# A change to a kernel

A Trainium2 kernel in Tile for eight cores. Each change is traced through the code before it is run; then its result is given, and at the end why.

## The inputs

From the reference program:

~~~python
D_MODEL = 1024
BATCH = 1
SEQ = 512
DEPTH = 1
N_META = 16
N_HEADS = 8
N_KV_HEADS = 2
HEAD_DIM = 128
Q_PER_KV = N_HEADS // N_KV_HEADS
ATTN_WIDTH = N_HEADS * HEAD_DIM
KV_WIDTH = N_KV_HEADS * HEAD_DIM
WINDOW = 128
BLOCK = 128
LRU_WIDTH = D_MODEL
LRU_BLOCKS = 8
LRU_BLOCK_DIM = LRU_WIDTH // LRU_BLOCKS
CONV_WIDTH = 4
LRU_C = 8.0
N_GROUPS = 4
EXPERTS_PER_GROUP = 4
N_EXPERTS = N_GROUPS * EXPERTS_PER_GROUP
TOP_K = 2
EXPERT_FF = 512
N_BRANCHES = 2
IN_WIDTH = ATTN_WIDTH + 2 * KV_WIDTH + 2 * LRU_WIDTH + N_BRANCHES * D_MODEL
IN_SPLITS = (ATTN_WIDTH, ATTN_WIDTH + KV_WIDTH, ATTN_WIDTH + 2 * KV_WIDTH,
             ATTN_WIDTH + 2 * KV_WIDTH + LRU_WIDTH, ATTN_WIDTH + 2 * KV_WIDTH + 2 * LRU_WIDTH)
EPS = 1e-6
NEG_INF = -1e30
kernel_name = 'hybrid_rglru_swa_hmoe_encoder_block'
~~~

The reference program's inputs, by name, type and shape, before any split over the cores:

~~~text
x: bfloat16 [1, 512, 1024]
meta_tokens: bfloat16 [16, 1024]
norm_mix_g: bfloat16 [1, 1024]
w_in: bfloat16 [1, 1024, 5632]
conv_w: bfloat16 [1, 4, 1024]
conv_b: bfloat16 [1, 1024]
lru_w_a: bfloat16 [1, 2, 8, 128, 128]
lru_b_a: bfloat16 [1, 2, 1024]
lru_w_x: bfloat16 [1, 2, 8, 128, 128]
lru_b_x: bfloat16 [1, 2, 1024]
lru_lambda: bfloat16 [1, 2, 1024]
attn_sink: bfloat16 [1, 8]
w_attn_branch: bfloat16 [1, 1024, 1024]
w_rec_branch: bfloat16 [1, 1024, 1024]
w_out: bfloat16 [1, 1024, 1024]
norm_ffn_g: bfloat16 [1, 1024]
w_group: bfloat16 [1, 1024, 4]
b_group: bfloat16 [1, 4]
w_router: bfloat16 [1, 1024, 16]
b_router: bfloat16 [1, 16]
moe_w_gate: bfloat16 [1, 16, 1024, 512]
moe_w_up: bfloat16 [1, 16, 1024, 512]
moe_w_down: bfloat16 [1, 16, 512, 1024]
final_norm_g: bfloat16 [1024]
~~~

## The kernel

This version passes the check below. Parts that the changes do not touch are left out, as marked.

~~~python
import numpy as np
from concourse import mybir
import concourse.bass as bass
from concourse.libnrt import PhysicalAddress
from concourse.replica_groups import get_dma_mask_from_physical, logical_to_physical_core_id
FP = mybir.dt.float32
BF = mybir.dt.bfloat16
AF = mybir.ActivationFunctionType
OP = mybir.AluOpType
AX = mybir.AxisListType
CORES = ("core_a", "core_b", "hbm")
NCORE = 8
D = 1024
KT = 8
T = 528
META = 16
REAL = 512
OWN = 64
EPS = 1e-6
NF = 12
def input_shard_spec():
    return {
# ... lines 23 to 34 left out
def _const_table():
    p = np.arange(128)
    tri = (p[:, None] < p[None, :]).astype(np.float64)
    sel = (p[:, None] % 16 == np.arange(16)[None, :]).astype(np.float64)
    tab = np.concatenate([tri, sel], axis=1)
    import ml_dtypes
    return tab.astype(ml_dtypes.bfloat16)
def kernel(tc, ins, outs):
# ... lines 43 to 56 left out
    ):
        def S(shape, dt, name, tag=None, bufs=None):
            if tag is None:
                return sb.tile(shape, dt, name=name)
            return sb.tile(shape, dt, name=name, tag=tag, bufs=bufs)
        def F(shape, dt, name):
            return S(shape, dt, name, tag="f", bufs=NF)
        def P1(shape, dt=FP):
            return ps1.tile(shape, dt, name="bank")
        def P2():
            return ps2.tile([128, 2, 512], FP, name="bank2")
# ... lines 68 to 81 left out
        ) as cc:
            def send(dst, src, sem, **pattern):
                inc = cc.remote_dma_broadcast_einops(dst[:], src[:], remote_sem=sem, **pattern)
                cc.wait_inc(sem, inc, acquire=[dst[:]])
            TO_OWNER = "R (S b) a f -> S (R b) a f"
            def send_cols(dst, src, sem):
                send(dst.rearrange("p r c t -> p r (c t)"), src.rearrange("p r c t -> p r (c t)"), sem,
                     rearrange="R p S f -> S p R f")
# ... lines 90 to 95 left out
            def xhalf(h):
                nc.sync.dma_start(out=xall[:, :, h * 512:(h + 1) * 512],
                                  in_=x[0, :, h * 512:(h + 1) * 512].rearrange("(i p) f -> p i f", p=128))
# ... lines 99 to 103 left out
            def wcols(name, col):
                t = S([128, KT, 128], BF, name, name, 1)
                nc.sync.dma_start(
                    out=t[:], in_=w_in[0, :, bass.ds(col, 128)].rearrange("(k p) n -> p k n", p=128))
                return t
# ... lines 109 to 124 left out
            def wfull(name, src, after=None):
                t = S([128, KT, D], BF, name, "big", 3)
                if after is not None:
                    nc.vector.tensor_copy(t[0:1, 0, 0:1], after)
                nc.sync.dma_start(out=t[:], in_=src[0, :, :].rearrange("(k p) n -> p k n", p=128))
                return t
# ... lines 131 to 133 left out
            sinkb = S([128, 1], BF, "sinkb")
            wr = S([128, KT, 20], BF, "wr")
            bb = S([OWN, 20], BF, "bb")
            nc.sync.dma_start(out=ct[:], in_=const_dram[:, :])
            nc.sync.dma_start(out=wr[:, :, 0:4], in_=ins["w_group"][0, :, :].rearrange("(k p) n -> p k n", p=128))
            nc.sync.dma_start(out=wr[:, :, 4:20], in_=ins["w_router"][0, :, :].rearrange("(k p) n -> p k n", p=128))
            nc.sync.dma_start(out=bb[:, 0:4], in_=ins["b_group"][0:1, :].broadcast_to([OWN, 4]))
            nc.sync.dma_start(out=bb[:, 4:20], in_=ins["b_router"][0:1, :].broadcast_to([OWN, 16]))
            hres = S([OWN, D], BF, "hres")
            for a in range(4):
                nc.sync.dma_start(out=hres[16 * a:16 * a + 16, :], in_=x[0, bass.ds(pid * 16 + a * 128, 16), :])
            def wpart(t, src, ks, after=None):
                if after is not None:
                    nc.vector.tensor_copy(t[0:1, ks.start, 0:1], after)
                nc.sync.dma_start(out=t[:, ks, :], in_=src.rearrange("(k p) n -> p k n", p=128)[:, ks, :])
            Wr = S([128, KT, D], BF, "Wr", "big", 3)
            wpart(Wr, ins["w_rec_branch"][0, :, :], slice(0, 2))
            PE_, ACT_, DVE_, POOL_ = (mybir.EngineType.PE, mybir.EngineType.Activation, mybir.EngineType.DVE,
                                      mybir.EngineType.Pool)
            def warm(n, lhsT, rhs):
                pw = P1([128, 512])
                for _ in range(n):
                    nc.tensor.matmul(pw[:lhsT.shape[-1], :], lhsT, rhs, start=True, stop=True)
            def halves(ap):
                return ap.rearrange("p (j n) -> p j n", j=2)
            with tc.manual_schedule(engines={PE_, ACT_, DVE_, POOL_}):
# ... lines 160 to 230 left out
                def half(i, h):
                    return xall[:, i, h * 512:(h + 1) * 512]
                def sq_act(i, h):
                    nc.scalar.activation(junk[:, 0:512], half(i, h), AF.Square, accum_out=ss[:, h, i:i + 1])
                def sq_dve(i, h):
                    nc.vector.scalar_tensor_tensor(junk2[:, 0:512], half(i, h), 1.0, half(i, h), op0=OP.mult, op1=OP.mult,
                                                   accum_out=ss[:, h, i:i + 1])
                pts = {}
                def trans(k):
                    pts[k] = P1([128, 512], BF)
                    for i in range(4):
                        nc.tensor.transpose(pts[k][:, i * 128:(i + 1) * 128], xt[i][:, k * 128:(k + 1) * 128], ident)
                def split(k):
                    split_h(k)
                    split_l(k)
                def split_h(k):
                    nc.scalar.activation(nh[k][:, META:T], pts[k][:], AF.Identity, scale=gT[:, k:k + 1])
                def split_l(k):
                    nc.vector.scalar_tensor_tensor(nl[k][:, META:T], pts[k][:], gT[:, k:k + 1], nh[k][:, META:T],
                                                   op0=OP.mult, op1=OP.subtract)
                def mm_x(k):
                    for src in (nh, nl):
                        for j in range(2):
                            nc.tensor.matmul(zx[:, j, 0:264], w_xr[:, k, :], src[k][:, j * 264:(j + 1) * 264],
                                             start=(k == 0 and src is nh), stop=(k == KT - 1 and src is nl))
                def own_copy(kk):
                    for c in range(2):
                        nc.gpsimd.tensor_copy(nown[:, c, kk, 0:128], nhl[:, c, kk, bass.ds(j_p * 128 + META, 128)])
# ... lines 259 to 273 left out
                split(1)
                nc.scalar.copy(nhl[:, 0, :, 0:META], gm[:])
                nc.vector.tensor_tensor(nhl[:, 1, :, 0:META], gm[:], nhl[:, 0, :, 0:META], op=OP.subtract)
                split(2)
# ... lines 278 to 286 left out
                pms = P1([128, 128])
                nc.tensor.matmul(pms[:META, 0:1], sel8[:], msum[:], start=True, stop=True)
                nc.vector.tensor_copy(ss[:META, 0, 4:5], pms[:META, 0:1])
                nc.vector.tensor_scalar(rinv[:], ss[:, 0, :], 1.0 / D, EPS, op0=OP.mult, op1=OP.add)
# ... lines 291 to 303 left out
                split_h(7)
                nc.scalar.copy(rhl[:, :, 0], rinv[:, 0:5])
                mm_x(4)
                nc.vector.tensor_tensor(rhl[:, :, 1], rinv[:, 0:5], rhl[:, :, 0], op=OP.subtract)
                mm_x(5)
                prt = P1([128, 128], BF)
                nc.tensor.transpose(prt[:10, :], rhl[:].rearrange("p i c -> p (i c)"), ident)
                nc.scalar.copy(rinvT[:], prt[:10, :])
                split_l(7)
                rj = S([128, 1], FP, "rj")
# ... lines 314 to 316 left out
                for i in range(4):
                    nc.tensor.matmul(pr[:, 0, i * 128:(i + 1) * 128], hot[:, i, :], rinvT[:], start=True, stop=True)
                nc.tensor.matmul(pr[:, 1, 0:META], hot[:, 4, :], rinvT[:, 0:META], start=True, stop=True)
                nc.scalar.copy(Rr[:, META:T], pr[:, 0, :])
                nc.vector.tensor_copy(Rr[:, 0:META], pr[:, 1, 0:META])
                own_copy(slice(7, 8))
# ... lines 323 to 337 left out
                for i in range(4):
                    st = S([128, 401], FP, f"st{i}", "st", 4)
                    W_ = (min(3, i + 1) - max(0, i - 1) + 1) * 128 + META
# ... lines 341 to 351 left out
                def kc(f):
                    for k in range(KT):
                        for c in range(2):
                            f(k, c, (k, c) == (0, 0), (k, c) == (KT - 1, 1))
# ... lines 356 to 362 left out
                def mm_q(ks):
                    for k in ks:
                        for src in (nh, nl):
                            nc.tensor.matmul(zq[:], w_q[:, k, :], src[k][:, META:T],
                                             start=(k == 0 and src is nh), stop=(k == KT - 1 and src is nl))
                mm_q(range(0, 5))
                nc.vector.tensor_tensor(halves(xrp[:, 2:2 + T]), zx[:, :, 0:264], halves(Rr[:]), op=OP.mult)
# ... lines 370 to 383 left out
                nc.vector.tensor_tensor(k32[:, 0:128], pk[:, 0:128], Rr[:, bass.ds(j_v * 128 + META, 128)], op=OP.mult)
                nc.scalar.copy(xch[:], xc[:])
                nc.scalar.activation(skv[:, 2, :], pv[:, 0:128], AF.Identity, scale=rj[:])
                nc.vector.tensor_copy(skv[:, 0, :], k32[:, 0:128])
# ... lines 388 to 396 left out
                for g in range(4):
                    pg = P2()
                    for src in (xch, xcl):
                        for j in range(2):
                            nc.tensor.matmul(pg[:, j, 0:264], lw[:, g, :], src[:, j * 264:(j + 1) * 264],
                                             start=src is xch, stop=src is xcl)
                    t = F([128, T], FP, f"tau{g}")
                    bcol = (g // 2) if g % 2 == 0 else 2 + g // 2
# ... lines 405 to 431 left out
                def mm_y(ks):
                    for k in ks:
                        for src in (nh, nl):
                            nc.tensor.matmul(zy[:], w_yr[:, k, :], src[k][:, META:T],
                                             start=(k == 0 and src is nh), stop=(k == KT - 1 and src is nl))
                mm_y(range(0, 6))
                pvm = ps2.tile([META, 2, 128], BF, name="bank2")
# ... lines 439 to 471 left out
                def by_owner(ap):
                    return ap.rearrange("p (a s b) -> p s a b", s=8, b=16)
                def owners(t, c, a0=0, a1=4):
                    return t[:, :, c, 16 * a0:16 * a1].rearrange("p s (a b) -> p s a b", b=16)
# ... lines 476 to 478 left out
                def scores(i):
# ... lines 480 to 492 left out
                    W_ = nk + META
                    bs = 0 if i == 3 else 16 + boff
                    nc.vector.scalar_tensor_tensor(st[:, 0:W_], ps[:, 0:W_], scale, bias[:, bs:bs + W_],
                                                   op0=OP.mult, op1=OP.add)
                    mx = S([128, 4], FP, f"mx{i}")
                    nc.vector.tensor_reduce(mx[:, 0:1], st[:, 0:W_ + 1], axis=AX.X, op=OP.max)
                    nc.vector.tensor_scalar(mx[:, 1:2], mx[:, 0:1], -1.0, None, op0=OP.mult)
                    nc.scalar.activation(st[:, 0:W_ + 1], st[:, 0:W_ + 1], AF.Exp, bias=mx[:, 1:2], accum_out=mx[:, 2:3])
                    segs = [(ko + s * 128, 128) for s in range(nb_)] + [(mo, META)]
                    return st, mx, segs, b0, nb_
                def recip(i):
                    mx = pend[i][1]
                    nc.vector.reciprocal(mx[:, 3:4], mx[:, 2:3])
                def scale_p(i, st, mx, segs, b0, nb_):
                    W_ = nb_ * 128 + META
                    nc.scalar.activation(st[:, 0:W_], st[:, 0:W_], AF.Identity, scale=mx[:, 3:4])
                def probs(i, st, mx, segs, b0, nb_):
                    pT = P1([128, 4, 128])
                    Ph = S([128, 4, 128], BF, f"Ph{i}", "Ph", 2)
                    Pl = S([128, 4, 128], BF, f"Pl{i}", "Pl", 2)
                    for si, (so, sn) in enumerate(segs):
                        nc.tensor.transpose(pT[:sn, si, :], st[:, so:so + sn], idf[:])
                    nc.scalar.copy(Ph[:, 0:nb_, :], pT[:, 0:nb_, :])
                    nc.scalar.copy(Ph[:META, nb_, :], pT[:META, nb_, :])
                    nc.vector.tensor_tensor(Pl[:, 0:nb_, :], pT[:, 0:nb_, :], Ph[:, 0:nb_, :], op=OP.subtract)
                    nc.vector.tensor_tensor(Pl[:META, nb_, :], pT[:META, nb_, :], Ph[:META, nb_, :], op=OP.subtract)
                    return Ph, Pl
                def weigh(i, PP, st, mx, segs, b0, nb_):
                    if i % 2 == 0:
                        po_t[i // 2] = P1([128, 256])
                    po = po_t[i // 2][:, (i % 2) * 128:(i % 2) * 128 + 128]
                    nseg = len(segs)
                    full = [(n, si) for n in range(3) for si in range(nseg - 1)] + [(n, nseg - 1) for n in range(3)]
                    for n, si in full:
                        cp, cv = combos[n]
                        so, sn = segs[si]
                        vv = (vm[:, 0, :], vm[:, 1, :]) if si == nseg - 1 else (kv[:, b0 + si, 2, :], kv[:, b0 + si, 3, :])
                        nc.tensor.matmul(po, vv[cv], PP[cp][:sn, si, :], start=(n, si) == full[0], stop=(n, si) == full[-1])
                def attn_out(n):
                    src = by_owner(po_t[n][:])
                    h_, l_ = owners(sA, 0, 2 * n, 2 * n + 2), owners(sA, 1, 2 * n, 2 * n + 2)
                    nc.scalar.copy(h_, src)
                    nc.vector.tensor_tensor(l_, src, h_, op=OP.subtract)
                sG = S([128, 8, 2, 64], FP, "sG", "sg", 1)
                zg = []
                def gate(c, ks):
                    if not zg:
                        zg.append(P2())
                    for k in ks:
                        for src in (nh, nl):
                            nc.tensor.matmul(zg[0][:, c, :], w_g[:, k, c, :], src[k][:, META:T],
                                             start=(k == 0 and src is nh), stop=(k == KT - 1 and src is nl))
                zr = [F([128, REAL], FP, f"zr{c}") for c in range(2)]
                def gate_r(c):
                    nc.vector.tensor_tensor(zr[c][:], zg[0][:, c, :], Rr[:, META:T], op=OP.mult)
                def gate_act(c):
                    nc.scalar.activation(owners(sG, c), by_owner(zr[c][:]), AF.Tanh, scale=0.5)
                pend = [scores(0)]
                pxr = P1([128, 8, 64], BF)
                for k in range(KT):
                    nc.tensor.transpose(pxr[:, k, :], hres[:, k * 128:(k + 1) * 128], ident[:OWN, :OWN])
                xTo = S([128, 8, 64], BF, "xTo")
                nc.scalar.copy(xTo[:], pxr[:])
                mm_y(range(6, KT))
                y = F([128, REAL], FP, "y")
                nc.vector.tensor_tensor(y[:], zy[:], Rr[:, META:T], op=OP.mult)
                y2 = F([128, REAL], FP, "y2")
                nc.gpsimd.tensor_tensor(y2[:], y[:], y[:], op=OP.mult)
                nc.gpsimd.tensor_scalar(y2[:], y2[:], 0.044715, 1.0, op0=OP.mult, op1=OP.add)
                nc.gpsimd.tensor_tensor(y2[:], y2[:], y[:], op=OP.mult)
                pend.append(scores(1))
                hs = []
                def decay_in(dr, eng):
                    eng.tensor_tensor(tp_t[dr][:], tp_t[dr][:], ix_t[dr][:], op=OP.mult)
                def recur(dr):
                    a, u = a_t[dr], tp_t[dr]
                    h = F([128, T], FP, f"hd_scan{dr}")
                    if dr == 0:
                        nc.vector.tensor_tensor_scan(h[:], a[:], u[:], 0.0, op0=OP.mult, op1=OP.add)
                    else:
                        nc.vector.tensor_tensor_scan(h[:, ::-1], a[:, ::-1], u[:, ::-1], 0.0, op0=OP.mult, op1=OP.add)
                    hs.append(h)
                decay_in(0, nc.vector)
                recip(0)
                scale_p(0, *pend[0])
                pend.append(scores(2))
                recip(1)
                scale_p(1, *pend[1])
                recur(0)
                nc.scalar.activation(y2[:], y2[:], AF.Tanh, scale=0.7978845608028654)
                pend.append(scores(3))
                decay_in(1, nc.gpsimd)
                yg = F([128, REAL], FP, "yg")
                nc.gpsimd.tensor_tensor(yg[:], y2[:], y[:], op=OP.mult)
                nc.gpsimd.tensor_tensor(yg[:], yg[:], y[:], op=OP.add)
                gate(0, range(0, 4))
                recip(2)
                recur(1)
                recip(3)
                P_0 = probs(0, *pend[0])
                scale_p(2, *pend[2])
                scale_p(3, *pend[3])
                rec = F([128, REAL], FP, "rec")
                nc.vector.tensor_tensor(rec[:], hs[0][:, META:T], hs[1][:, META:T], op=OP.add)
                gate(0, range(4, KT))
                P_1 = probs(1, *pend[1])
                rg = F([128, REAL], FP, "rg")
                nc.vector.scalar_tensor_tensor(rg[:], rec[:], 0.5, yg[:], op0=OP.mult, op1=OP.mult)
                gate(1, range(0, 2))
                weigh(0, P_0, *pend[0])
                P_2 = probs(2, *pend[2])
                sB = S([128, 8, 2, 64], BF, "sB")
                nc.scalar.copy(owners(sB, 0), by_owner(rg[:]))
                nc.vector.tensor_tensor(owners(sB, 1), by_owner(rg[:]), owners(sB, 0), op=OP.subtract)
                send_cols(dB, sB[:], cc.sems[1])
                Wg = [S([128, KT, 512], BF, f"Wg{e}", tag, 1) for e, tag in ((0, "wg0"), (1, "xx"))]
                wpart(Wg[0], ins["moe_w_gate"][0, 0, :, :], slice(0, 4), sB[0:1, 7, 1, 0:1])
                wpart(Wg[0], ins["moe_w_gate"][0, 0, :, :], slice(4, 8), sB[0:1, 7, 1, 0:1])
                weigh(1, P_1, *pend[1])
                P_3 = probs(3, *pend[3])
                gate(1, range(2, 4))
                weigh(2, P_2, *pend[2])
                weigh(3, P_3, *pend[3])
                gate(1, range(4, KT))
                attn_out(0)
                attn_out(1)
                send_cols(dA, sA[:], cc.sems[0])
                wpart(Wg[1], ins["moe_w_gate"][0, 1, :, :], slice(0, 4), sA[0:1, 7, 1, 63:64])
                gate_r(0)
                gate_r(1)
                gate_act(0)
                gate_act(1)
                nc.scalar.activation(prime[:, 2:3], sG[:, 0, 1, 0:1], AF.Sqrt, bias=epsb[:], scale=0.0)
                send_cols(dG, sG[:], cc.sems[2])
                wpart(Wg[1], ins["moe_w_gate"][0, 1, :, :], slice(4, 8), sG[0:1, 7, 1, 63:64])
            def moe(name, src, k, n, tag, bufs, after=None, eng=nc.vector):
                t = S([128, 2, k, n], BF, name, tag, bufs)
                for e in range(2):
                    if after is not None:
                        eng.tensor_copy(t[0:1, e, 0, 0:1], after)
                    nc.sync.dma_start(out=t[:, e, :, :], in_=src[0, e, :, :].rearrange("(k p) n -> p k n", p=128))
                return [t[:, 0, :, :], t[:, 1, :, :]]
            HV = (slice(0, 4), slice(4, 8))
            def mm64(pp, W, hl, ms, ks, fresh=True):
                for m in ms:
                    for k in ks:
                        for c in range(2):
                            nc.tensor.matmul(pp[m // 4][:, m % 4, :], W[:, k, m * 128:(m + 1) * 128], hl[:, k, c, :],
                                             start=fresh and m % 4 == 0 and k == 0 and c == 0,
                                             stop=m % 4 == 3 and k == KT - 1 and c == 1)
            def banks64():
                return [P1([128, 4, 64]), P1([128, 4, 64])]
            def gain(j, n=OWN):
                return g23[:, j, :].rearrange("p (k o) -> p k o", o=1).broadcast_to([128, KT, n])
            with tc.manual_schedule(engines={PE_, ACT_, DVE_, POOL_}):
                pa = banks64()
                mm64(pa, Wr, dB, range(8), range(KT))
                pb = banks64()
                mm64(pb, Wa, dA, range(8), range(KT))
                m2 = F([128, 8, 64], FP, "m2")
                m1 = F([128, 8, 64], FP, "m1")
                mhl = S([128, 8, 2, 64], BF, "mhl", "w_k", 1)
                for n, hv in enumerate(HV):
                    nc.vector.scalar_tensor_tensor(m2[:, hv, :], dG[:, hv, 1, :], 1.0, pa[n][:], op0=OP.add, op1=OP.mult)
                Wu = moe("Wu", ins["moe_w_up"], KT, 512, "zz", 1, m2[0:1, 0, 0:1])
                pd = [P2()[:, 0, 0:256].rearrange("p (m c) -> p m c", m=4) for _ in HV]
                for n, hv in enumerate(HV):
                    nc.tensor.matmul(pd[n], ident2[:], xTo[:, hv, :], start=True, stop=False)
                for n, hv in enumerate(HV):
                    nc.vector.scalar_tensor_tensor(m1[:, hv, :], dG[:, hv, 0, :], 1.0, pb[n][:], op0=OP.add, op1=OP.mult)
                    nc.vector.tensor_add(m1[:, hv, :], m1[:, hv, :], m2[:, hv, :])
                    nc.scalar.copy(mhl[:, hv, 0, :], m1[:, hv, :])
                    nc.vector.tensor_tensor(mhl[:, hv, 1, :], m1[:, hv, :], mhl[:, hv, 0, :], op=OP.subtract)
                    if n == 0:
                        for m in range(8):
                            mm64(pd, Wo, mhl, (m,), range(0, 4), False)
                mm64(pd, Wo, mhl, range(0, 4), range(4, KT), False)
                mm64(pd, Wo, mhl, range(4, 8), range(4, KT), False)
                nc.gpsimd.memset(xb[0:OWN, 2:4, :], 0.0)
                u = F([128, 8, 64], FP, "un")
                uh = S([128, 8, 64], BF, "uh")
                ul = S([128, 8, 64], BF, "ul")
                nb = S([OWN, D], BF, "nb", "w_v", 1)
                sq2 = F([128, 8, 64], BF, "sq2")
                ppr = P1([128, 512])
                plg = P1([128, 512])
                def hidden(n):
                    hv = HV[n]
                    nc.vector.tensor_tensor(u[:, hv, :], pd[n], ghalf[:, hv].rearrange(
                        "p (k o) -> p k o", o=1).broadcast_to([128, 4, OWN]), op=OP.mult)
                    nc.scalar.copy(uh[:, hv, :], u[:, hv, :])
                    nc.scalar.activation(sq2[:, hv, :], pd[n], AF.Square, scale=0.5)
                def sumsq(n):
                    for k in range(4 * n, 4 * n + 4):
                        nc.tensor.matmul(ppr[:OWN, 0:1], sq2[:, k, :], onesb[:, 0:1], start=k == 0, stop=k == KT - 1)
                def turn(n):
                    ptn = P1([128, 512], BF)
                    for k in range(4):
                        nc.tensor.transpose(ptn[:OWN, k * 128:(k + 1) * 128], uh[:, 4 * n + k, :], ident)
                    return ptn
                def logits(n):
                    for k in range(4 * n, 4 * n + 4):
                        for c in (uh, ul):
                            nc.tensor.matmul(plg[:OWN, 0:20], c[:, k, :], wr[:, k, :], start=k == 0 and c is uh,
                                             stop=k == KT - 1 and c is ul)
                def low(n):
                    nc.vector.tensor_tensor(ul[:, HV[n], :], u[:, HV[n], :], uh[:, HV[n], :], op=OP.subtract)
                incs = []
                def half(n):
                    ch = slice(n * 512, n * 512 + 512)
                    incs.append(cc.remote_dma_broadcast_einops(
                        nall[:, :, ch], nb[:, ch], remote_sem=cc.sems[3],
                        repeat="R (a b) f -> S (R b) a f", sizes=dict(a=4, b=16)))
                hidden(0)
                pt0 = turn(0)
                hidden(1)
                nc.vector.tensor_copy(nb[:, 0:512], pt0[:OWN, :])
                half(0)
                low(0)
                sumsq(0)
                pt1 = turn(1)
                sumsq(1)
                low(1)
                rt = S([OWN, 2], FP, "rt")
                nc.scalar.activation(rt[:, 0:1], ppr[:OWN, 0:1], AF.Sqrt, bias=epsb[:OWN, :], scale=1.0 / D)
                nc.vector.reciprocal(rt[:, 1:2], rt[:, 0:1])
                r2 = rt[:, 1:2]
                nc.scalar.copy(nb[:, 512:1024], pt1[:OWN, :])
                logits(0)
                logits(1)
                half(1)
                cc.wait_inc(cc.sems[3], sum(incs), acquire=[nall])
                warm(8, uh[:, 7, :], Wg[1][:, 0, :])
                L_ = S([OWN, 20], FP, "L")
                nc.vector.scalar_tensor_tensor(L_[:], plg[:OWN, 0:20], r2, bb[:], op0=OP.mult, op1=OP.add)
                tk = S([OWN, 16], FP, "tk")
                BIG = 1e30
                sel1 = S([OWN, 17], FP, "sel1")
                nc.gpsimd.tensor_copy(sel1[:, 16:17], r2)
                nc.vector.tensor_reduce(tk[:, 0:1], L_[:, 0:4], axis=AX.X, op=OP.max)
                gpen = S([OWN, 4], FP, "gpen")
                nc.vector.tensor_scalar(gpen[:], L_[:, 0:4], tk[:, 0:1], -BIG, op0=OP.is_lt, op1=OP.mult)
                nc.vector.tensor_scalar(tk[:, 1:2], tk[:, 0:1], -1.0, None, op0=OP.mult)
                E1 = S([OWN, 4, 4], FP, "E1")
                nc.vector.tensor_tensor(E1[:], L_[:, 4:20].rearrange("p (g e) -> p g e", g=4),
                                        gpen[:].rearrange("p (g o) -> p g o", o=1).broadcast_to([OWN, 4, 4]), op=OP.add)
                E1f = E1[:].rearrange("p g e -> p (g e)")
                h1hl = S([128, 2, 8, 64], BF, "h1hl", "w_k", 1)
                def low_of(n):
                    nc.vector.scalar_tensor_tensor(h1hl[:, 1, HV[n]], pd[n], 0.5, h1hl[:, 0, HV[n]],
                                                   op0=OP.mult, op1=OP.subtract)
                for n, hv in enumerate(HV):
                    nc.scalar.activation(h1hl[:, 0, hv], pd[n], AF.Identity, scale=0.5)
                gexp = S([OWN, 4], FP, "gexp")
                nc.scalar.activation(gexp[:], L_[:, 0:4], AF.Exp, bias=tk[:, 1:2], accum_out=tk[:, 2:3])
                top = S([OWN, 8], FP, "top")
                nc.vector.max(out=top[:], in_=E1f)
                nc.vector.tensor_scalar(sel1[:, 0:16], E1f, top[:, 1:2], 0.5, op0=OP.is_ge, op1=OP.mult)
                send(gall, sel1, cc.sems[4], repeat="R (a b) f -> S (R b) a f", sizes=dict(a=4, b=16))
                nc.vector.tensor_tensor(tk[:, 3:4], top[:, 0:1], top[:, 1:2], op=OP.subtract)
                nc.scalar.activation(tk[:, 4:5], tk[:, 3:4], AF.Tanh, scale=0.5)
                gA1 = S([OWN, 16], FP, "gA1")
                nc.vector.scalar_tensor_tensor(gA1[:], E1f, top[:, 0:1], sel1[:, 0:16], op0=OP.is_ge, op1=OP.subtract)
                low_of(0)
                low_of(1)
                warm(3, uh[:, 6, :], Wg[1][:, 0, :])
                pyT = {}
                TQ = (slice(0, 32), slice(32, 64))
                def base(q):
                    if q == 0:
                        pyT[q] = [P2(), P2()]
                        pyT["s"] = [pyT[q][0][:, 1, :], pyT[q][1][:, 1, :]]
                        pyT[q] = [t[:, 0, 0:128].rearrange("p (m c) -> p m c", m=4) for t in pyT[q]]
                    else:
                        pyT[q] = [P1([128, 4, 32])[:], P1([128, 4, 32])[:]]
                    for n, hv in enumerate(HV):
                        for c in range(2):
                            nc.tensor.matmul(pyT[q][n], ident, h1hl[:, c, hv, TQ[q]], start=c == 0, stop=False)
                msk = S([128, 4, 2], BF, "msk")
                nc.vector.tensor_scalar(msk[:], gall[:, :, bass.ds(pid_v * 2, 2)], 0.0, None, op0=OP.is_gt)
                far = S([128, 4, 2], FP, "far")
                nc.vector.tensor_scalar(far[:], gall[:, :, bass.ds(pid_v * 2, 2)], 0.0, 10000.0, op0=OP.is_le, op1=OP.mult)
                nc.vector.reciprocal(tk[:, 5:6], tk[:, 2:3])
                gts = S([OWN, 16], FP, "gts")
                nc.vector.scalar_tensor_tensor(gA1[:], gA1[:], tk[:, 4:5], sel1[:, 0:16], op0=OP.mult, op1=OP.add)
                nc.vector.tensor_scalar(gts[:], gA1[:], tk[:, 5:6], None, op0=OP.mult)
                send(wall, gts, cc.sems[12], repeat="R (a b) f -> S (R b) a f", sizes=dict(a=4, b=16))
                gh = S([128, 4, 2], FP, "gh")
                nc.gpsimd.tensor_scalar(gh[:], wall[:, :, bass.ds(pid_p * 2, 2)], 0.5, None, op0=OP.mult)
                ppos = P1([128, 4, 2])
                for a in range(4):
                    for b in range(a + 1):
                        nc.tensor.matmul(ppos[:, a, :], tri if b == a else onesb[:], msk[:, b, :], start=b == 0, stop=b == a)
                base(0)
                warm(1, uh[:, 5, :], Wg[1][:, 0, :])
                pos = S([128, 4, 2], FP, "pos")
                nc.vector.tensor_tensor(pos[:], far[:], ppos[:], op=OP.add)
                Wd = moe("Wd", ins["moe_w_down"], 4, D, "big", 3, pos[0:1, 0, 0:1], nc.gpsimd)
            cb = S([128, 4, D], BF, "cb", "big", 3)
            cmax = S([1, 1], mybir.dt.int32, "cmax")
            def count():
                mall = S([128, 4, 16], BF, "mall")
                nc.vector.tensor_scalar(mall[:], gall[:, :, 0:16], 0.0, None, op0=OP.is_gt)
                pcn = P1([128, 512])
                for a in range(4):
                    nc.tensor.matmul(pcn[0:1, 0:16], onesb[:, 0:1], mall[:, a, :], start=a == 0, stop=a == 3)
                nc.vector.tensor_reduce(cmax[:], pcn[0:1, 0:16], axis=AX.X, op=OP.max)
            def moe_pass(n):
                tg = f"_{n}"
                ps_ = pos
                if n:
                    ps_ = S([128, 4, 2], FP, "pos" + tg)
                    nc.vector.tensor_scalar(ps_[:], pos[:], -128.0 * n, None, op0=OP.add)
                Pm = F([128, 4, 2, 128], BF, "Pm" + tg)
                Pg = F([128, 4, 2, 128], BF, "Pg" + tg)
                for e in range(2):
                    for a in range(4):
                        nc.vector.tensor_scalar(Pm[:, a, e, :], iota[:], ps_[:, a, e:e + 1], gall[:, a, 16:17],
                                                op0=OP.is_equal, op1=OP.mult)
                for e in range(2):
                    for a in range(4):
                        nc.gpsimd.tensor_scalar(Pg[:, a, e, :], iota[:], ps_[:, a, e:e + 1], gh[:, a, e:e + 1],
                                                op0=OP.is_equal, op1=OP.mult)
                XT = S([128, 2, 8, 128], BF, "XT" + tg, "sg", 1)
                for e in range(2):
                    for j in range(2):
                        px = P1([128, 4, 128])
                        for a in range(4):
                            for jj in range(4):
                                dt_ = 4 * j + jj
                                nc.tensor.matmul(px[:, jj, :], nall[:, a, dt_ * 128:(dt_ + 1) * 128],
                                                 Pm[:, a, e, :], start=a == 0 and jj == 0, stop=a == 3 and jj == 3)
                        if j == 0:
                            nc.scalar.copy(XT[:, e, 0:4, :], px[:])
                        else:
                            nc.vector.tensor_copy(XT[:, e, 4:8, :], px[:])
                if n == 0:
                    count()
                hds = []
                for e in range(2):
                    pg, pu = P1([128, 4, 128]), P1([128, 4, 128])
                    for W, dst in ((Wg[e], pg), (Wu[e], pu)):
                        for m in range(4):
                            for k in range(KT):
                                nc.tensor.matmul(dst[:, m, :], W[:, k, m * 128:(m + 1) * 128],
                                                 XT[:, e, k, :], start=k == 0, stop=k == KT - 1)
                    hd = S([128, 4, 128], BF, f"hd{e}" + tg, f"hd{e}", 1)
                    th = F([128, 4, 128], FP, f"th{e}" + tg)
                    nc.scalar.activation(th[:], pg[:], AF.Tanh, scale=0.5)
                    nc.vector.scalar_tensor_tensor(th[:], th[:], 1.0, pg[:], op0=OP.add, op1=OP.mult)
                    nc.vector.tensor_tensor(hd[:], th[:], pu[:], op=OP.mult)
                    hds.append(hd)
                nc.scalar.activation(prime[:, 1:2], th[:, 0, 0:1], AF.Sqrt, bias=epsb[:], scale=0.0)
                if n == 0:
                    holder.append(nc.values_load(cmax[:], min_val=0, max_val=REAL))
                GT, Y = [], []
                for e in range(2):
                    ptg = P1([128, 4, 128], BF)
                    for a in range(4):
                        nc.tensor.transpose(ptg[:, a, :], Pg[:, a, e, :], ident)
                    gte = S([128, 4, 128], BF, f"GT{e}" + tg, f"GT{e}", 1)
                    nc.scalar.copy(gte[:], ptg[:])
                    GT.append(gte)
                for e in range(2):
                    ye = F([128, D], BF, f"Y{e}" + tg)
                    for h in range(2):
                        py = P1([128, 512])
                        for m in range(4):
                            nc.tensor.matmul(py[:], hds[e][:, m, :], Wd[e][:, m, h * 512:(h + 1) * 512],
                                             start=m == 0, stop=m == 3)
                        if h == 0:
                            nc.scalar.copy(ye[:, 0:512], py[:])
                        else:
                            nc.vector.tensor_copy(ye[:, 512:1024], py[:])
                    Y.append(ye)
                for a in range(4):
                    for h in range(2):
                        ch = slice(h * 512, h * 512 + 512)
                        pc = P1([128, 512])
                        for e in range(2):
                            nc.tensor.matmul(pc[:], GT[e][:, a, :], Y[e][:, ch], start=e == 0, stop=e == 1)
                        if n > 1:
                            nc.vector.tensor_tensor(cb[:, a, ch], cb[:, a, ch], pc[:], op=OP.add)
                        elif h == 1:
                            nc.scalar.copy(cb[:, a, ch], pc[:])
                        else:
                            nc.vector.tensor_copy(cb[:, a, ch], pc[:])
            of = [S([32, D], BF, f"of{q}", ("w_xr", "w_q")[q], 1) for q in range(2)]
            def exchange(dst, s):
                for q in range(2):
                    inc = 0
                    for a in (2 * q, 2 * q + 1):
                        inc += cc.remote_dma_broadcast_einops(dst[:, a:a + 1, :], cb[:, a:a + 1, :],
                                                              remote_sem=cc.sems[s + q], rearrange=TO_OWNER)
                    cc.wait_inc(cc.sems[s + q], inc, acquire=[dst[:, 2 * q:2 * q + 2, :]])
            def finish(parts, tg):
                v2 = S([128, 2, 8, 32], BF, "v2" + tg, "w_yr", 1)
                sq3 = F([128, 2, 8, 32], BF, "sq3" + tg)
                r3 = S([32, 2, 2], FP, "r3" + tg)
                pss, pf = {}, {}
                def total(q):
                    for m in range(8):
                        for a in range(2):
                            for n, cd in enumerate(parts):
                                nc.tensor.matmul(pyT[q][m // 4][:, m % 4, a * 16:(a + 1) * 16],
                                                 cd[:, 2 * q + a, m * 128:(m + 1) * 128], sel, start=False,
                                                 stop=m % 4 == 3 and a == 1 and n == len(parts) - 1)
                def squared(q, n):
                    nc.scalar.activation(sq3[:, q, HV[n]], pyT[q][n], AF.Square)
                def scaled(q, n):
                    nc.vector.tensor_tensor(v2[:, q, HV[n]], pyT[q][n], gain(1, 32)[:, HV[n], :], op=OP.mult)
                def rows(q):
                    pss[q] = pyT["s"][q]
                    for k in range(KT):
                        nc.tensor.matmul(pss[q][:32, 0:1], sq3[:, q, k, :], onesb[:, 0:1], start=k == 0, stop=k == KT - 1)
                    nc.scalar.activation(r3[:, q, 0:1], pss[q][:32, 0:1], AF.Sqrt, bias=epsb[:32, :], scale=1.0 / D)
                    nc.vector.reciprocal(r3[:, q, 1:2], r3[:, q, 0:1])
                def turned(q):
                    pf[q] = [P1([128, 384], BF), P1([128, 640], BF)]
                    for k in range(KT):
                        n, c = (0, k) if k < 3 else (1, k - 3)
                        nc.tensor.transpose(pf[q][n][:32, c * 128:(c + 1) * 128], v2[:, q, k, :], ident)
                def gather(q):
                    r = r3[:, q, 1:2]
                    nc.scalar.activation(of[q][:, 0:384], pf[q][0][:32, :], AF.Identity, scale=r)
                    nc.vector.tensor_scalar(of[q][:, 384:1024], pf[q][1][:32, :], r, None, op0=OP.mult)
                with tc.manual_schedule(engines={PE_, ACT_, DVE_, POOL_}):
                    total(0)
                    base(1)
                    for q in range(2):
# ... lines 923 to 946 left out
            exchange(cd, 5)
            with tc.If(holder[0] > 128, preferred_fallthrough_block=False, label="more") as more:
                for n in range(1, 4):
                    moe_pass(n)
# ... lines 951 to 953 left out
                inc = cc.remote_dma_broadcast_einops(wall[:], gts[:], remote_sem=cc.sems[13],
                                                     repeat="R (a b) f -> S (R b) a f", sizes=dict(a=4, b=16))
                cc.wait_inc(cc.sems[13], inc, acquire=[wall[:]], block_collective=True)
                to_root()
            with more.Else():
# ... lines 959 to 966 left out
~~~

## The check

Each version is built for the chip and then run in the instruction-level simulator with its race detector on. The run must end, and the outputs must be finite and agree with the reference within bounds. A version can fail by a data race, a semaphore race, a deadlock, NaN or inf, wrong values, a read of memory that it has not written, or a refusal by the build. The simulator fills memory that was never written with NaN and refuses most reads of bytes that still belong to an earlier tile. Tile gives a tile its slot at its first write; tiles of one tag take their slots in the order in which the code first writes them, while other ready work may be reordered; a deadlock over slots is found when the kernel is built.

## Change 1, to the kernel above

~~~diff
--- before.py
+++ after.py
@@ -690,11 +690,10 @@
                     for k in range(4):
                         nc.tensor.transpose(ptn[:OWN, k * 128:(k + 1) * 128], uh[:, 4 * n + k, :], ident)
                     return ptn
-                def logits(n):
+                def logits(n, c, first=False, last=False):
                     for k in range(4 * n, 4 * n + 4):
-                        for c in (uh, ul):
-                            nc.tensor.matmul(plg[:OWN, 0:20], c[:, k, :], wr[:, k, :], start=k == 0 and c is uh,
-                                             stop=k == KT - 1 and c is ul)
+                        nc.tensor.matmul(plg[:OWN, 0:20], c[:, k, :], wr[:, k, :], start=first and k == 4 * n,
+                                         stop=last and k == 4 * n + 3)
                 def low(n):
                     nc.vector.tensor_tensor(ul[:, HV[n], :], u[:, HV[n], :], uh[:, HV[n], :], op=OP.subtract)
                 incs = []
@@ -710,16 +709,18 @@
                 half(0)
                 low(0)
                 sumsq(0)
+                logits(0, uh, True)
                 pt1 = turn(1)
+                logits(1, uh)
                 sumsq(1)
                 low(1)
+                logits(0, ul)
+                logits(1, ul, False, True)
+                nc.vector.tensor_copy(nb[:, 512:1024], pt1[:OWN, :])
                 rt = S([OWN, 2], FP, "rt")
                 nc.scalar.activation(rt[:, 0:1], ppr[:OWN, 0:1], AF.Sqrt, bias=epsb[:OWN, :], scale=1.0 / D)
                 nc.vector.reciprocal(rt[:, 1:2], rt[:, 0:1])
                 r2 = rt[:, 1:2]
-                nc.scalar.copy(nb[:, 512:1024], pt1[:OWN, :])
-                logits(0)
-                logits(1)
                 half(1)
                 cc.wait_inc(cc.sems[3], sum(incs), acquire=[nall])
                 warm(8, uh[:, 7, :], Wg[1][:, 0, :])
~~~

### Trace

1. The diff, hunk by hunk.
 - Hunk 1 rewrites `logits(n)` as `logits(n, c, first=False, last=False)`. The inner loop over `(uh, ul)` goes, and `start`/`stop` come from the flags. It touches `plg[:OWN, 0:20]` (a PSUM bank of tag "bank"), `uh`/`ul` and `wr`.
 - Hunk 2a places `logits(0, uh, True)` before `turn(1)` and `logits(1, uh)` after it. This touches `plg`, and the first-write order of tag "bank".
 - Hunk 2b places `logits(0, ul)` and `logits(1, ul, False, True)` after `low(1)`.
 - Hunk 2c moves the copy of `pt1` into `nb[:, 512:1024]` from ScalarE to VectorE, ahead of the Sqrt. The two old `logits` calls go. No semaphore line changes.

2. Do the new flags form one accumulation group? Running the four calls:
 - `logits(0, uh, True)`: k=0 has `first and k == 0`, so start=True; k=1,2,3 have start False; `last` is False, so no stop.
 - `logits(1, uh)`: k=4..7, start False, stop False.
 - `logits(0, ul)`: k=0..3, start False, because `first` is False even at k=0.
 - `logits(1, ul, False, True)`: k=4..6 without stop, and k=7 satisfies `k == 4 * n + 3`, so stop=True.
 That is 16 matmuls with one start, issued first, and one stop, issued last. The old form also had 16: 8 values of k by 2 operands. The set of (c, k) pairs is equal, so the sum differs only in fp32 order. No term is dropped or doubled.

3. Can another start clear the bits of `plg` while its group is open? The Trainium skill's PSUM page says that a first matmul clears the written-bits of the whole 2 KiB bank over the quadrants written, and that transposes of 2-byte elements clear them too. Between the start and the stop of `plg`, TensorE runs `turn(1)` into `ptn` and `sumsq(1)` into `ppr`. Both are separate `P1` tiles: `ppr = P1([128, 512])` and `plg = P1([128, 512])` each fill 2 KiB in fp32, and `ptn = P1([128, 512], BF)` is padded to a bank. Live tiles do not share a bank, so no clear there reaches `plg`. In reverse, the start in `logits(0, uh, True)` falls inside the open `ppr` group (`start=k == 0` in `sumsq(0)`, stop in `sumsq(1)`), but in another bank. Both partial sums survive.

4. Are the operands written before each read? In code order, `hidden(0)` and `hidden(1)` write `uh[:, 0:4]` and `uh[:, 4:8]` through `nc.scalar.copy(uh[:, hv, :], u[:, hv, :])`, both before any logits call. `low(0)` writes `ul[:, 0:4]` before `sumsq(0)`, and `low(1)` writes `ul[:, 4:8]` immediately before `logits(0, ul)`. The first read of `ul` at k=4 is in the last call, later still. `wr` was loaded in columns 0:4 and 4:20, exactly the 20 that are read. The cross-engine waits follow from these traced accesses. Shapes are unchanged: 128 by 64 stationary, 128 by 20 moving, output 64 by 20, bf16 inputs and fp32 output.

5. Does the new slot order jam? The first-write order of tag "bank" was `pt0`, `ppr`, `pt1`, `plg`; it is now `pt0`, `ppr`, `plg`, `pt1`. The pool's buffer count is left out. The previous holders `pa` and `pb` are drained by the `m2` and `m1` instructions, all earlier on VectorE. Two `P2` tiles `pd` stay live and each fills two banks, leaving at most four banks for `ps1`.
 - With four slots, `pt0`, `ppr`, `plg` and `pt1` take the four released by `pa` and `pb`.
 - With three slots, `pt1` takes that of `pt0`, released by `nc.vector.tensor_copy(nb[:, 0:512], pt0[:OWN, :])`. On VectorE that copy follows only the two `hidden` multiplies and precedes `low(0)`, so nothing it needs comes after `turn(1)`.
 - With two slots, `pt1` would need `ppr` or `plg` released, and those readers come after `turn(1)`: a cycle.
 The printed tiles never settle the count as two or more than two by themselves; it rests on a left-out line, though `banks64` opened twice in succession suggests four. The two-slot case remains a small open risk rather than a finding.

6. Do the later tiles of the tag follow? `warm(8, ...)` takes a new bank. `pt0` is drained by then, and `pt1` is drained by the moved copy, whose only producer, `turn(1)`, is earlier on TensorE. The next ones (`warm(3)`, `ppos`, `warm(1)`) can reuse `ppr` after the Sqrt and `plg` after the `L_` instruction, both issued earlier on their engines. Swapping which slot `plg` and `pt1` hold adds no dependency on a later instruction.

7. Is the moved copy legal and ordered? `nc.vector.tensor_copy(nb[:, 512:1024], pt1[:OWN, :])` reads bf16 from PSUM and writes bf16 to SBUF. The PSUM page allows VectorE reads of any element-aligned dtype, and the narrow-write rule concerns writes into PSUM only. There is one tensor input, so the two-PSUM-input rule does not arise. The shape is 64 by 512 on both sides.
 While `half(0)` may still be sending `nb[:, 0:512]`, this copy writes columns 512:1024, which are disjoint bytes. `half(1)` sends those columns and comes after the copy in code, so the traced write orders it. `pt1` has no other reader, so removing the ScalarE copy leaves nothing without its writer.

8. Does VectorE or ScalarE stall in a loop? VectorE now runs `low(1)`, the `pt1` copy, then `reciprocal`. The copy waits for `turn(1)`, which needs `uh` half 1 from ScalarE and a slot. `reciprocal` waits for the Sqrt, which waits for `sumsq(1)`, which needs `sq2` half 1, already issued. TensorE's `logits(1, ul, ...)` waits for `low(1)`, which is ahead of the copy and needs only `u` and `uh`. All edges run backwards in code order, so no cycle appears apart from the slot question in step 5.

9. Are the semaphore and the final reader intact? `incs` receives two entries, from `half(0)` and `half(1)`, and `cc.wait_inc(cc.sems[3], sum(incs), acquire=[nall])` still follows both. `L_` reads `plg[:OWN, 0:20]` after the stop matmul, whose write is traced. `r2` still comes from `rt[:, 1:2]`. Reordering the fp32 sum moves the logits only by rounding.

10. Weighing: no fault follows from any printed line. The riskiest new access is `plg` held open across `turn(1)` and `sumsq(1)`; separate `P1` tiles and the single start at `first and k == 4 * n` close it. The residue is the unseen buffer count of the bank pool, where two slots would deadlock at build. The forecast is that the version passes.

Verdict before the run: it passes the check (chance of passing: 93 in 100).

### Result

The version passed the check.

## Why change 1 passed

A near version read memory that it had not written, or went out of bounds:

~~~text
concourse.bass_interp.WorkerFailure: Worker process crashed during simulation: 1 (exit code 1), 2 (exit code 1), 3 (exit code 1), 4 (exit code 1), 5 (exit code 1), 6 (exit code 1), 7 (exit code 1), 8 (exit code 1)
Worker 1 raised RuntimeError: Attempt to read data for sbuf tensor ul_1249 (id: 127) accessed memory that's uninitialized
(The other workers' errors are in this exception's `raised`, and on stderr.)
~~~

From that version to this one:

~~~diff
--- before.py
+++ after.py
@@ -714,7 +714,7 @@
                 logits(1, uh)
                 sumsq(1)
+                low(1)
                 logits(0, ul)
                 logits(1, ul, False, True)
-                low(1)
                 nc.vector.tensor_copy(nb[:, 512:1024], pt1[:OWN, :])
                 rt = S([OWN, 2], FP, "rt")
~~~

The split into per-operand calls sets when each half of `ul` is first read. `low(0)` writes only `ul[:, 0:4]`. `logits(0, ul)` reads k=0 to 3 and `logits(1, ul, False, True)` reads k=4 to 7. The line that keeps this right is `low(1)`, which writes `ul[:, 4:8]` ahead of both calls.

The deciding rule comes from the Tile model and the message: dependencies come from the accesses in the order the code writes them. A read placed before its writer has no write to wait for, and the simulator refuses most reads of bytes never written, as the message shows here for `ul`. The near version differs only in moving `low(1)` below `logits(1, ul, False, True)`. Its message, `sbuf tensor ul_1249` "uninitialized", names the tensor but not the reader; the k=4 matmul of `logits(1, ul, False, True)` is likely, since `low(0)` covers k=0 to 3. In the kernel before the change, `low(1)` stood before `logits(0)` and `logits(1)`.

The sum also stays whole: 16 matmuls, one start at k=0 of `uh`, one stop at k=7 of `ul`. `turn(1)` and `sumsq(1)` write other banks, so by the PSUM page the flag clears of `turn(1)` cannot reach `plg`. The copy into `nb[:, 512:1024]` still precedes `half(1)`.

On a chip. No chip run of this version is shown, and a pass in the simulator leaves that open.

The trace in hindsight. Step 4 decided it: it placed `low(1)` before `logits(0, ul)` and put the first read of k=4 in the last call, the very order the near version breaks. Steps 2 and 3 closed the flags and the banks. Step 5 rested on the left-out buffer count of the bank pool; the pass settles that the new order `pt0`, `ppr`, `plg`, `pt1` does not jam, so the two-slot cycle is absent. Step 10 ranked the open `plg` group as riskiest, while the near version broke at `ul`, already closed in step 4.

To carry over. When a matmul loop over high and low operands is split into separate calls and moved among their producers, check for each call that every slice it reads is written by an earlier line, half by half, as well as that one start and one stop remain.
